# A change to a kernel

A Trainium2 kernel in Tile for eight cores. Each change is traced through the code before it is run; then its result is given, and at the end why.

## The reference

~~~python
import jax, jax.numpy as jnp
from jax import lax
import numpy as np
D_MODEL = 2048
BATCH = 1
SEQ = 512
DEPTH = 1
CHUNK = 64
W_A = D_MODEL // 2
W_B = D_MODEL // 2
D_MIX = W_A + W_B
H_A = 8
D_K = W_A // H_A
D_V = W_A // H_A
CONV_WIDTH = 31
N_IN = 4 * W_A + 3 * W_B
EPS = 1e-6
LB_FLOOR = 1e-30
kernel_name = "hgrn2_conformer_hybrid_trunk"
def rmsnorm(x, g):
    xf = x.astype(jnp.float32)
    y = xf * lax.rsqrt(jnp.mean(xf * xf, axis=-1, keepdims=True) + EPS)
    return (y * g.astype(jnp.float32)).astype(x.dtype)
def layernorm(x, g, b):
    xf = x.astype(jnp.float32)
    mu = jnp.mean(xf, axis=-1, keepdims=True)
    var = jnp.mean(jnp.square(xf - mu), axis=-1, keepdims=True)
    y = (xf - mu) * lax.rsqrt(var + EPS)
    return (y * g.astype(jnp.float32) + b.astype(jnp.float32)).astype(x.dtype)
def layer_lower_bounds(lb_logits):
    p = jax.nn.softmax(lb_logits.astype(jnp.float32), axis=0)
    return jnp.cumsum(p, axis=0) - p[0:1]
def hgrn2_mixer(q, fz, iv, lb, norm_g):
    B, T, _ = q.shape
    nc = T // CHUNK
    def heads(u, d):
        return u.astype(jnp.float32).reshape(B, nc, CHUNK, H_A, d).transpose(1, 0, 3, 2, 4)
    lb_h = lb.astype(jnp.float32).reshape(H_A, 1, D_K)
    zq = heads(q, D_K) * (D_K ** -0.5)
    zf = heads(fz, D_K)
    v = heads(iv, D_V)
    log_lb = jnp.log(jnp.maximum(lb_h, LB_FLOOR))
    log_f = jnp.logaddexp(log_lb, jnp.log1p(-lb_h) + jax.nn.log_sigmoid(zf))
    k = (1.0 - lb_h) * jax.nn.sigmoid(-zf)
    causal = jnp.tril(jnp.ones((CHUNK, CHUNK), dtype=bool))[:, :, None]
    def step(S, inp):
        qc, kc, vc, gc = inp
        b = jnp.cumsum(gc, axis=-2)
        diff = b[..., :, None, :] - b[..., None, :, :]
        decay = jnp.where(causal, jnp.exp(jnp.where(causal, diff, 0.0)), 0.0)
        scores = jnp.einsum('bhtk,bhtsk,bhsk->bhts', qc, decay, kc)
        o = jnp.einsum('bhts,bhsv->bhtv', scores, vc) \
            + jnp.einsum('bhtk,bhkv->bhtv', qc * jnp.exp(b), S)
        b_last = b[..., -1:, :]
        S_new = jnp.exp(b_last[..., 0, :])[..., None] * S \
            + jnp.einsum('bhsk,bhsv->bhkv', kc * jnp.exp(b_last - b), vc)
        return S_new, o
    S0 = jnp.zeros((B, H_A, D_K, D_V), jnp.float32)
    _, o = lax.scan(step, S0, (zq, k, v, log_f))
    o = o.transpose(1, 0, 3, 2, 4).reshape(B, T, H_A, D_V)
    o = o * lax.rsqrt(jnp.mean(o * o, axis=-1, keepdims=True) + EPS) * norm_g.astype(jnp.float32)
    return o.reshape(B, T, W_A).astype(q.dtype)
def conformer_conv(u, ug, dw_k, dw_b, ln_g, ln_b):
    a = u * jax.nn.sigmoid(ug)
    y = lax.conv_general_dilated(
        a, dw_k.astype(a.dtype)[:, None, :],
        window_strides=(1,), padding=[(CONV_WIDTH - 1, 0)],
        dimension_numbers=('NWC', 'WIO', 'NWC'), feature_group_count=W_B)
    y = y + dw_b.astype(y.dtype)
    y = layernorm(y, ln_g, ln_b)
    return jax.nn.silu(y)
def setup_float32(seed: int = 0) -> dict:
    key = jax.random.key(0)
    ks = jax.random.split(key, 12)
    f32 = jnp.float32
    x = jax.random.normal(ks[0], (BATCH, SEQ, D_MODEL), f32)
    pre_norm_g = 1.0 + 0.05 * jax.random.normal(ks[1], (DEPTH, D_MODEL), f32)
    post_norm_g = 1.0 + 0.05 * jax.random.normal(ks[2], (DEPTH, D_MODEL), f32)
    w_in = jax.random.normal(ks[3], (DEPTH, D_MODEL, N_IN), f32) * D_MODEL ** -0.5
    lb_logits = 0.5 * jax.random.normal(ks[4], (DEPTH, W_A), f32)
    hg_norm_g = 1.0 + 0.05 * jax.random.normal(ks[5], (DEPTH, D_V), f32)
    dw_kernel = jax.random.normal(ks[6], (DEPTH, CONV_WIDTH, W_B), f32) * CONV_WIDTH ** -0.5
    dw_bias = 0.02 * jax.random.normal(ks[7], (DEPTH, W_B), f32)
    conv_ln_g = 1.0 + 0.05 * jax.random.normal(ks[8], (DEPTH, W_B), f32)
    conv_ln_b = 0.02 * jax.random.normal(ks[9], (DEPTH, W_B), f32)
    w_out = jax.random.normal(ks[10], (DEPTH, D_MIX, D_MODEL), f32) * D_MIX ** -0.5
    return {"x": x, "pre_norm_g": pre_norm_g, "post_norm_g": post_norm_g, "w_in": w_in,
            "lb_logits": lb_logits, "hg_norm_g": hg_norm_g, "dw_kernel": dw_kernel,
            "dw_bias": dw_bias, "conv_ln_g": conv_ln_g, "conv_ln_b": conv_ln_b, "w_out": w_out}
def reference_float32(x, pre_norm_g, post_norm_g, w_in, lb_logits, hg_norm_g, dw_kernel,
              dw_bias, conv_ln_g, conv_ln_b, w_out):
    lower_bounds = layer_lower_bounds(lb_logits)
    split_pts = [W_A, 2 * W_A, 3 * W_A, 4 * W_A, 4 * W_A + W_B, 4 * W_A + 2 * W_B]
    for l in range(DEPTH):
        h = rmsnorm(x, pre_norm_g[l])
        proj = jnp.einsum('btd,dn->btn', h, w_in[l].astype(h.dtype))
        q, fz, iv, gate_a, u, ug, gate_b = jnp.split(proj, split_pts, axis=-1)
        o_a = hgrn2_mixer(q, fz, iv, lower_bounds[l], hg_norm_g[l]) * jax.nn.silu(gate_a)
        o_b = conformer_conv(u, ug, dw_kernel[l], dw_bias[l], conv_ln_g[l], conv_ln_b[l]) \
            * jax.nn.silu(gate_b)
        mixed = jnp.concatenate([o_a, o_b], axis=-1)
        y = jnp.einsum('btm,md->btd', mixed, w_out[l].astype(mixed.dtype))
        x = x + rmsnorm(y, post_norm_g[l])
    return x
_drawn_inputs = setup_float32
def setup_float32(seed=0):
    import zlib
    import numpy as np
    out = dict(_drawn_inputs(seed))
    spreads = {}
    factors = {'dw_bias': 3.836, 'conv_ln_g': 2.777, 'conv_ln_b': 7.651}
    for name, (base, spread) in spreads.items():
        noise = np.random.default_rng([zlib.crc32(name.encode()), seed]).standard_normal(out[name].shape)
        drawn = base * np.exp(spread * noise) if base else spread * noise
        out[name] = __import__('jax').numpy.asarray(drawn.astype(out[name].dtype))
    for name, factor in factors.items():
        out[name] = (out[name] * factor).astype(out[name].dtype)
    return out
def setup_inputs():
    return {k: jnp.asarray(v).astype(jnp.bfloat16) for k, v in setup_float32(0).items()}
def reference(**inputs):
    out = reference_float32(**{k: v.astype(jnp.float32) for k, v in inputs.items()})
    return jax.tree.map(lambda v: v.astype(jnp.bfloat16), out)
~~~

## The kernel

This version passes the check below. Lines that stand in the diff are not repeated here, as marked.

~~~python
import numpy as np
import ml_dtypes
import concourse.bass as bass
import concourse.tile as tile
from concourse import mybir
F32 = mybir.dt.float32
BF = mybir.dt.bfloat16
U16 = mybir.dt.uint16
ALU = mybir.AluOpType
ACT = mybir.ActivationFunctionType
AX = mybir.AxisListType
P = 128
T = 512
# ... lines 14 to 19 stand in the diff
LEVELS = [1, 2, 4, 8, 16, 32, 64]
GROUPS = [list(range(8))]
G_Q, G_F, G_V, G_GA, G_U, G_UG, G_GB = range(7)
R_LB, R_HG, R_DB, R_LG, R_LBI, R_DW, R_ALL = 16, 17, 18, 19, 20, 21, 52
def input_shard_spec():
    ax = ("core_a", "core_b", "hbm")
    return {
        "lb_logits": (None, ax),
        "dw_kernel": (None, None, ax),
# ... lines 29 to 35 stand in the diff
    masks = []
    for m in LEVELS:
        nb = P // (2 * m)
# ... lines 39 to 55 stand in the diff
    x = ins["x"][0]
# ... lines 57 to 142 stand in the diff
            nc.scalar.activation(ja[:], xt[i][:, 0:1024], ACT.Square, accum_out=st[:, 0:1])
# ... lines 144 to 152 stand in the diff
                ps = pt.tile([P, 4, P], F32, name="tp", tag="pt")
                for k in range(4):
                    nc.tensor.matmul(ps[:, k, :], lhsT=xt[i][:, (kk + k) * P:(kk + k + 1) * P], rhs=dg[:],
                                     start=True, stop=True)
                if (kk // 4) % 2 == 0:
                    nc.vector.tensor_tensor(
                        out=hT[:, kk:kk + 4, i * P:(i + 1) * P], in0=ps[:],
                        in1=vt[:, kk:kk + 4].unsqueeze(2).to_broadcast([P, 4, P]), op=ALU.mult)
                else:
                    for k in range(4):
                        nc.scalar.mul(hT[:, kk + k, i * P:(i + 1) * P], ps[:, k, :], vt[:, kk + k:kk + k + 1])
        def project(g):
            ps = pp.tile([P, T], F32, name="pj", tag="pp")
# ... lines 166 to 221 stand in the diff
            nc.tensor.matmul(dps[:, c, :], lhsT=k0[:, c * P:(c + 1) * P], rhs=q0[:, c * P:(c + 1) * P],
# ... lines 223 to 261 stand in the diff
        kn = wk.tile([P, 3, P], BF, name="kn", bufs=1)
        nc.scalar.copy(kn[:], kn_ps[:])
        ups = pt.tile([P, 3, P], F32, name="ups", tag="pt")
        for c in range(3):
            nc.tensor.matmul(ups[:, c, :], lhsT=kn[:, c, :], rhs=vsb[:, c, :], start=True, stop=True)
        st1 = wk.tile([P, 3, P], F32, name="st1", bufs=1)
        stb = wk.tile([P, 3, P], BF, name="stb", bufs=1)
# ... lines 269 to 275 stand in the diff
            nc.tensor.matmul(ops[:, sl], lhsT=vsb[:, c, :], rhs=S[:, sl], start=True, stop=(c == 0))
            if c:
                nc.tensor.matmul(ops[:, sl], lhsT=stb[:, c - 1, :], rhs=qf[:, sl], start=False, stop=True)
# ... lines 279 to 355 stand in the diff
~~~

## The check

Each version is built for the chip and then run in the instruction-level simulator with its race detector on. The run must end, and the outputs must be finite and agree with the reference within bounds. A version can fail by a data race, a semaphore race, a deadlock, NaN or inf, wrong values, a read of memory that it has not written, or a refusal by the build. The simulator fills memory that was never written with NaN and refuses most reads of bytes that still belong to an earlier tile. Tile gives a tile its slot at its first write; tiles of one tag take their slots in the order in which the code first writes them, while other ready work may be reordered; a deadlock over slots is found when the kernel is built.

## Change 1, to the kernel above

~~~diff
--- before.py
+++ after.py
@@ -14,6 +14,7 @@
 D = 2048
 KT = D // P
 NTT = T // P
+DS = D // 8
 TAPS = 31
 EPS = 1e-6
 LB_FLOOR = 1e-30
@@ -29,7 +30,10 @@
         "dw_bias": (None, ax),
         "conv_ln_g": (None, ax),
         "conv_ln_b": (None, ax),
+        "post_norm_g": (None, ax),
+        "w_out": (None, None, ax),
     }
+C_MASK, C_ONE2, C_ALL = 0, 448, 456
 def _const_tables():
     s = np.arange(P)[:, None]
     ident = np.eye(P, dtype=np.float32)
@@ -39,17 +43,15 @@
         t = np.concatenate([np.arange(j * 2 * m + m, j * 2 * m + 2 * m) for j in range(nb)])[None, :]
         masks.append(((s // (2 * m)) == (t // (2 * m))) & ((s % (2 * m)) < m))
     masks = np.concatenate(masks, axis=1).astype(np.float32)
-    blk8 = ((s // 8) == (s.T // 8)).astype(np.float32) / D
-    sel = np.zeros((P, 2 * P), np.float32)
-    sel[0:16:2, 0:P] = 1.0 / 1024
-    sel[1:16:2, P:] = 1.0 / 1024
-    one2 = np.zeros((P, 4), np.float32)
+    one2 = np.zeros((P, 8), np.float32)
     one2[:, 0] = 1.0
     one2[:, 3] = 1.0
-    onesv = np.full((P, P), 1.0 / P, np.float32)
-    cb = np.concatenate([ident, masks, sel, one2, onesv], axis=1).astype(ml_dtypes.bfloat16)
-    return cb, blk8
-C_ID, C_MASK, C_SEL, C_ONE2, C_ONESV, C_ALL = 0, 128, 128 + 448, 576 + 256, 836, 964
+    one2[:, 4] = 1.0 / P
+    cb = np.concatenate([masks, one2], axis=1).astype(ml_dtypes.bfloat16)
+    sel = np.zeros((16, 2), np.float32)
+    sel[0::2, 0] = 1.0 / 1024
+    sel[1::2, 1] = 1.0 / 1024
+    return ident.astype(ml_dtypes.bfloat16), cb, sel
 def kernel(tc: tile.TileContext, ins: dict, outs: list) -> None:
     nc = tc.nc
     out = outs[0]
@@ -57,86 +59,98 @@
     w_in = ins["w_in"][0]
     w_out = ins["w_out"][0]
     pid = nc.partition_id()
-    cb_np, blk8_np = _const_tables()
+    id_np, cb_np, sel_np = _const_tables()
+    id_d = nc.inline_tensor(id_np, name="idtab")
     cb_d = nc.inline_tensor(cb_np, name="cbtab")
-    blk8_d = nc.inline_tensor(blk8_np, name="blk8tab")
+    sel_d = nc.inline_tensor(sel_np, name="seltab")
     from contextlib import ExitStack
     with ExitStack() as es:
         const = es.enter_context(tc.sbuf_pool(name="const", bufs=1))
         big = es.enter_context(tc.sbuf_pool(name="big", bufs=1))
         wk = es.enter_context(tc.sbuf_pool(name="wk", bufs=2))
-        pp = es.enter_context(tc.psum_pool(name="pp", bufs=3))
+        pp = es.enter_context(tc.psum_pool(name="pp", bufs=2))
         pt = es.enter_context(tc.psum_pool(name="pt", bufs=3))
         po = es.enter_context(tc.psum_pool(name="po", bufs=1))
+        nc.scalar.preload_act_table_set("sigmoid_and_others")
+        xt = [big.tile([P, D], BF, name=f"x{i}") for i in range(NTT)]
+        wg = {g: big.tile([P, KT, P], BF, name=f"w{g}") for g in range(7)}
+        wo = big.tile([P, KT, DS], BF, name="wo")
+        def load_x(i):
+            nc.sync.dma_start(out=xt[i][:], in_=x[i * P:(i + 1) * P, :])
+        def load_w(g):
+            nc.sync.dma_start(
+                out=wg[g][:],
+                in_=w_in[:, bass.ds(pid * P + g * 1024, P)].rearrange("(k p) n -> p k n", p=P))
+        ident_t = const.tile([P, P], BF, name="ident")
+        ident = ident_t[:]
+        vec = const.tile([R_ALL, P], BF, name="vec")
         cb = const.tile([P, C_ALL], BF, name="cb")
-        xt = []
-        for i in range(NTT):
-            t_ = big.tile([P, D], BF, name=f"x{i}")
-            nc.sync.dma_start(out=t_[:], in_=x[i * P:(i + 1) * P, :])
-            xt.append(t_)
-            if i == 0:
-                nc.scalar.dma_start(out=cb[:], in_=cb_d[:, :])
-        vec = const.tile([R_ALL, P], BF, name="vec")
-        nc.scalar.dma_start(out=vec[0:16, :], in_=ins["pre_norm_g"].rearrange("a (k p) -> (a k) p", p=P))
-        nc.gpsimd.dma_start(out=vec[R_LB:R_LB + 1, :], in_=ins["lb_logits"][:, :])
+        sel = const.tile([16, 2], F32, name="sel")
+        gpost = const.tile([P, DS], BF, name="gpost")
+        nc.scalar.dma_start(out=ident, in_=id_d[:, :])
+        nc.gpsimd.dma_start(out=vec[0:16, :], in_=ins["pre_norm_g"].rearrange("a (k p) -> (a k) p", p=P))
+        load_x(0)
+        nc.scalar.dma_start(out=vec[R_LB:R_LB + 1, :], in_=ins["lb_logits"][:, :])
+        nc.scalar.dma_start(out=vec[R_DW:R_DW + TAPS, :], in_=ins["dw_kernel"][0])
         nc.gpsimd.dma_start(out=vec[R_HG:R_HG + 1, :], in_=ins["hg_norm_g"][:, :])
         nc.gpsimd.dma_start(out=vec[R_DB:R_DB + 1, :], in_=ins["dw_bias"][:, :])
         nc.gpsimd.dma_start(out=vec[R_LG:R_LG + 1, :], in_=ins["conv_ln_g"][:, :])
         nc.gpsimd.dma_start(out=vec[R_LBI:R_LBI + 1, :], in_=ins["conv_ln_b"][:, :])
-        nc.scalar.dma_start(out=vec[R_DW:R_DW + TAPS, :], in_=ins["dw_kernel"][0])
-        wg = {}
-        order = [G_UG, G_U, G_F, G_Q, G_V, G_GA, G_GB]
-        for j, g in enumerate(order):
-            t_ = big.tile([P, KT, P], BF, name=f"w{g}")
-            eng = nc.sync
-            eng.dma_start(
-                out=t_[:],
-                in_=w_in[:, bass.ds(pid * P + g * 1024, P)].rearrange("(k p) n -> p k n", p=P),
-            )
-            wg[g] = t_
-        wo = big.tile([P, 2, D], BF, name="wo")
-        for h in range(2):
-            nc.sync.dma_start(out=wo[:, h, :], in_=w_out[bass.ds(pid * P + h * 1024, P), :])
-        gpost = const.tile([P, 256], BF, name="gpost")
-        nc.scalar.dma_start(
-            out=gpost[:],
-            in_=ins["post_norm_g"].rearrange("a (f n) -> a f n", f=8).to_broadcast([16, 8, 256]),
-        )
-        blk8 = const.tile([P, P], F32, name="blk8")
-        nc.scalar.dma_start(out=blk8[:], in_=blk8_d[:, :])
-        xr = const.tile([P, NTT, 256], BF, name="xr")
-        for i in range(NTT):
-            nc.scalar.dma_start(
-                out=xr[:, i, :],
-                in_=x[bass.ds(pid * 16 + i * P, 16), :].rearrange("a (f n) -> a f n", f=8),
-            )
-        ident = cb[:, C_ID:C_ID + P]
-        one2 = cb[:, C_ONE2:C_ONE2 + 4]
-        onesv = cb[:, C_ONESV:C_ONESV + P]
+        load_x(1)
+        load_w(G_F)
+        load_x(2)
+        load_x(3)
+        for g in (G_Q, G_UG, G_U, G_V, G_GA, G_GB):
+            load_w(g)
+            if g == G_Q:
+                nc.sync.dma_start(out=cb[:], in_=cb_d[:, :])
+        nc.sync.dma_start(out=wo[:], in_=w_out.rearrange("(k p) n -> p k n", p=P))
+        nc.sync.dma_start(out=sel[:], in_=sel_d[:, :])
+        nc.sync.dma_start(out=gpost[:], in_=ins["post_norm_g"][:, :].to_broadcast([P, DS]))
+        negh = const.tile([P, 4], F32, name="negh")
+        nc.gpsimd.memset(negh[:], -0.5)
+        euler = const.tile([P, 1], F32, name="euler")
+        nc.gpsimd.memset(euler[:], float(np.e))
+        ones = const.tile([P, P], BF, name="ones")
+        nc.gpsimd.memset(ones[:], 1.0)
+        apad = big.tile([P, T + TAPS - 1], BF, name="apad")
+        nc.gpsimd.memset(apad[:, 0:TAPS - 1], 0.0)
+        kbs = []
+        for li in range(7):
+            kb = big.tile([P, T], BF, name=f"kb{li}")
+            nc.gpsimd.memset(kb[:], 0.0)
+            kbs.append(kb)
+        shall = big.tile([16, T], F32, name="shall")
+        mxa = [big.tile([P, 8, 256], BF, name=f"mxa{h}") for h in range(2)]
+        mxb = [big.tile([P, 8, 256], BF, name=f"mxb{h}") for h in range(2)]
+        fin = [big.tile([P, 8, DS + 2], BF, name=f"fin{i}") for i in range(NTT)]
+        cc = es.enter_context(tc.collective(
+            replica_groups=GROUPS, shared_outs=[t[:] for t in [shall] + mxa + mxb + fin], sems=9))
+        sem_i = [0]
+        def gather(dst, src, pattern):
+            s_ = cc.sems[sem_i[0]]
+            sem_i[0] += 1
+            inc = cc.remote_dma_broadcast_einops(dst[:], src, remote_sem=s_, repeat=pattern)
+            cc.wait_inc(s_, inc, acquire=[dst[:]])
         vps = pt.tile([P, R_ALL], BF, name="vps", tag="pt")
-        nc.tensor.transpose(vps[:], vec[:], cb[0:R_ALL, C_ID:C_ID + R_ALL])
+        nc.tensor.transpose(vps[:], vec[:], ident_t[0:R_ALL, 0:R_ALL])
         vt = const.tile([P, R_ALL], F32, name="vt")
         nc.vector.tensor_copy(vt[:], vps[:])
-        epst = const.tile([P, 1], F32, name="epst")
-        nc.vector.memset(epst[:], EPS)
         lbt = const.tile([P, 6], F32, name="lbt")
         lg = vt[:, R_LB:R_LB + 1]
-        nc.vector.tensor_tensor(out=lbt[:, 0:1], in0=lg, in1=lg, op=ALU.max)
-        nc.vector.tensor_tensor(out=lbt[:, 0:1], in0=lg, in1=lbt[:, 0:1], op=ALU.subtract)
-        nc.scalar.activation(lbt[:, 1:2], lbt[:, 0:1], ACT.Exp)
-        nc.vector.reciprocal(lbt[:, 2:3], lbt[:, 1:2])
-        nc.vector.tensor_tensor(out=lbt[:, 1:2], in0=lbt[:, 1:2], in1=lbt[:, 2:3], op=ALU.mult)
-        nc.vector.tensor_tensor(out=lbt[:, 3:4], in0=lbt[:, 1:2], in1=lbt[:, 1:2], op=ALU.subtract)
         oml = lbt[:, 4:5]
         lbf = lbt[:, 5:6]
-        nc.vector.tensor_scalar(oml, lbt[:, 3:4], -1.0, 1.0, ALU.mult, ALU.add)
-        nc.vector.tensor_scalar(lbf, lbt[:, 3:4], LB_FLOOR, None, ALU.max)
-        diag = big.tile([P, TAPS, P], BF, name="diag")
-        for k in range(TAPS):
-            eng = nc.gpsimd if k % 2 else nc.vector
-            eng.tensor_scalar(diag[:, k, :], ident, vt[:, R_DW + k:R_DW + k + 1], None, ALU.mult)
+        def lower_bound():
+            nc.vector.tensor_tensor(out=lbt[:, 0:1], in0=lg, in1=lg, op=ALU.max)
+            nc.vector.tensor_tensor(out=lbt[:, 0:1], in0=lg, in1=lbt[:, 0:1], op=ALU.subtract)
+            nc.gpsimd.tensor_tensor(out=lbt[:, 1:2], in0=euler[:], in1=lbt[:, 0:1], op=ALU.pow)
+            nc.vector.reciprocal(lbt[:, 2:3], lbt[:, 1:2])
+            nc.vector.tensor_tensor(out=lbt[:, 1:2], in0=lbt[:, 1:2], in1=lbt[:, 2:3], op=ALU.mult)
+            nc.vector.tensor_tensor(out=lbt[:, 3:4], in0=lbt[:, 1:2], in1=lbt[:, 1:2], op=ALU.subtract)
+            nc.vector.tensor_scalar(oml, lbt[:, 3:4], -1.0, 1.0, ALU.mult, ALU.add)
+            nc.vector.tensor_scalar(lbf, lbt[:, 3:4], LB_FLOOR, None, ALU.max)
         hT = big.tile([P, KT, T], BF, name="hT")
-        for i in range(NTT):
+        def transposed(i):
             st = wk.tile([P, 4], F32, name="st", bufs=4)
             ja = wk.tile([P, 1024], BF, name="ja")
             jb = wk.tile([P, 1024], BF, name="jb")
@@ -144,9 +158,9 @@
             nc.vector.scalar_tensor_tensor(
                 jb[:], xt[i][:, 1024:2048], 1.0, xt[i][:, 1024:2048], ALU.mult, ALU.mult,
                 accum_out=st[:, 1:2])
-            nc.vector.tensor_scalar(st[:, 2:3], st[:, 0:1], st[:, 1:2], 1.0 / D, ALU.add, ALU.mult)
-            nc.scalar.activation(st[:, 3:4], st[:, 2:3], ACT.Sqrt, bias=epst[:, 0:1])
-            nc.vector.reciprocal(st[:, 3:4], st[:, 3:4])
+            nc.vector.tensor_tensor(out=st[:, 2:3], in0=st[:, 0:1], in1=st[:, 1:2], op=ALU.add)
+            nc.vector.tensor_scalar(st[:, 2:3], st[:, 2:3], 1.0 / D, EPS, ALU.mult, ALU.add)
+            nc.gpsimd.tensor_tensor(out=st[:, 3:4], in0=st[:, 2:3], in1=negh[:, 0:1], op=ALU.pow)
             dg = wk.tile([P, P], BF, name="dg")
             nc.vector.tensor_scalar(dg[:], ident, st[:, 3:4], None, ALU.mult)
             for kk in range(0, KT, 4):
@@ -166,56 +180,76 @@
             for k in range(KT):
                 nc.tensor.matmul(ps[:], lhsT=wg[g][:, k, :], rhs=hT[:, k, :], start=(k == 0), stop=(k == KT - 1))
             return ps
-        apad = big.tile([P, T + TAPS - 1], BF, name="apad")
-        nc.gpsimd.memset(apad[:, 0:TAPS - 1], 0.0)
+        fps = pp.tile([P, T], F32, name="fps", tag="pp")
+        def project_f(i):
+            sl = slice(i * P, (i + 1) * P)
+            for k in range(KT):
+                nc.tensor.matmul(fps[:, sl], lhsT=wg[G_F][:, k, :], rhs=hT[:, k, sl],
+                                 start=(k == 0), stop=(k == KT - 1))
+        transposed(0)
+        transposed(1)
+        lower_bound()
+        project_f(0)
+        project_f(1)
+        transposed(2)
+        project_f(2)
+        transposed(3)
+        project_f(3)
+        diag = big.tile([P, TAPS, P], BF, name="diag")
+        def taps(lo, hi):
+            for k in range(lo, min(hi, TAPS)):
+                nc.gpsimd.tensor_scalar(diag[:, k, :], ident, vt[:, R_DW + k:R_DW + k + 1], None, ALU.mult)
+        ps = fps
+        sf = wk.tile([P, T], F32, name="sf", bufs=1)
+        snf = wk.tile([P, T], F32, name="snf", bufs=1)
+        nc.scalar.activation(snf[:], ps[:], ACT.Sigmoid, scale=-1.0)
+        nc.scalar.activation(sf[:], ps[:], ACT.Sigmoid)
+        Km = wk.tile([P, T], F32, name="Km", bufs=1)
+        nc.vector.tensor_scalar(Km[:], snf[:], oml, None, ALU.mult)
+        f = wk.tile([P, T], F32, name="f", bufs=1)
+        nc.vector.tensor_scalar(f[:], sf[:], oml, lbf, ALU.mult, ALU.add)
+        k0 = wk.tile([P, T], BF, name="k0", bufs=1)
+        nc.gpsimd.tensor_copy(k0[:], Km[:])
+        tots = [f]
+        for li, m in enumerate(LEVELS):
+            nb = T // (2 * m)
+            tv = tots[-1][:].rearrange("p (b two) -> p b two", two=2)
+            kv = Km[:].rearrange("p (b two m) -> p b two m", two=2, m=m)
+            kbv = kbs[li][:].rearrange("p (b two m) -> p b two m", two=2, m=m)
+            nc.gpsimd.tensor_copy(kbv[:, :, 0, :], kv[:, :, 0, :])
+            nc.vector.tensor_tensor(out=kv[:, :, 0, :], in0=kv[:, :, 0, :],
+                                    in1=tv[:, :, 1:2].to_broadcast([P, nb, m]), op=ALU.mult)
+            ntot = wk.tile([P, nb], F32, name=f"tot{li}", bufs=1)
+            nc.vector.tensor_tensor(out=ntot[:], in0=tv[:, :, 0], in1=tv[:, :, 1], op=ALU.mult)
+            tots.append(ntot)
+            taps(li * 5, li * 5 + 5)
+        tot = tots[-1]
+        kf = wk.tile([P, T], BF, name="kf", bufs=1)
+        nc.gpsimd.tensor_copy(kf[:], Km[:])
+        ps = project(G_Q)
+        qs = wk.tile([P, T], F32, name="qs", bufs=1)
+        nc.scalar.mul(qs[:], ps[:], float(P) ** -0.5)
+        q0 = wk.tile([P, T], BF, name="q0", bufs=1)
+        nc.scalar.copy(q0[:], qs[:])
+        Qm = wk.tile([P, T], F32, name="Qm", bufs=1)
+        nc.vector.tensor_tensor(out=Qm[:], in0=qs[:], in1=f[:], op=ALU.mult)
+        qbs = []
+        for li, m in enumerate(LEVELS):
+            nb = T // (2 * m)
+            qv = Qm[:].rearrange("p (b two m) -> p b two m", two=2, m=m)
+            tv = tots[li][:].rearrange("p (b two) -> p b two", two=2)
+            qb = wk.tile([P, T // 2], BF, name=f"qb{li}", bufs=1)
+            nc.scalar.copy(qb[:].rearrange("p (b m) -> p b m", m=m), qv[:, :, 1, :])
+            nc.vector.tensor_tensor(out=qv[:, :, 1, :], in0=qv[:, :, 1, :],
+                                    in1=tv[:, :, 0:1].to_broadcast([P, nb, m]), op=ALU.mult)
+            qbs.append(qb)
+        qf = wk.tile([P, T], BF, name="qf", bufs=1)
+        nc.scalar.copy(qf[:], Qm[:])
         ps = project(G_UG)
         sug = wk.tile([P, T], F32, name="sug", bufs=1)
         nc.scalar.activation(sug[:], ps[:], ACT.Sigmoid)
         ps = project(G_U)
         nc.vector.tensor_tensor(out=apad[:, TAPS - 1:], in0=ps[:], in1=sug[:], op=ALU.mult)
-        ps = project(G_F)
-        sf = wk.tile([P, T], F32, name="sf", bufs=1)
-        snf = wk.tile([P, T], F32, name="snf", bufs=1)
-        nc.scalar.activation(sf[:], ps[:], ACT.Sigmoid)
-        nc.scalar.activation(snf[:], ps[:], ACT.Sigmoid, scale=-1.0)
-        f = wk.tile([P, T], F32, name="f", bufs=1)
-        nc.vector.tensor_scalar(f[:], sf[:], oml, lbf, ALU.mult, ALU.add)
-        Km = wk.tile([P, T], F32, name="Km", bufs=1)
-        nc.vector.tensor_scalar(Km[:], snf[:], oml, None, ALU.mult)
-        k0 = wk.tile([P, T], BF, name="k0", bufs=1)
-        nc.gpsimd.tensor_copy(k0[:], Km[:])
-        cps = pp.tile([P, T], F32, name="cps", tag="pp")
-        for k in range(TAPS):
-            nc.tensor.matmul(cps[:], lhsT=diag[:, k, :], rhs=apad[:, k:k + T], start=(k == 0), stop=(k == TAPS - 1))
-        yb = big.tile([P, T], BF, name="yb")
-        ysq = wk.tile([P, T], BF, name="ysq", bufs=1)
-        nc.scalar.activation(yb[:], cps[:], ACT.Identity, bias=vt[:, R_DB:R_DB + 1])
-        nc.scalar.activation(ysq[:], cps[:], ACT.Square, bias=vt[:, R_DB:R_DB + 1])
-        sps = pt.tile([2, T], F32, name="sps", tag="pt")
-        nc.tensor.matmul(sps[:], lhsT=one2[:, 0:2], rhs=yb[:], start=True, stop=False)
-        nc.tensor.matmul(sps[:], lhsT=one2[:, 2:4], rhs=ysq[:], start=False, stop=True)
-        shl = big.tile([2, 2 * T], BF, name="shl")
-        nc.scalar.copy(shl[:, 0:T], sps[:])
-        nc.vector.tensor_tensor(out=shl[:, T:], in0=sps[:], in1=shl[:, 0:T], op=ALU.subtract)
-        shall = big.tile([16, 2 * T], BF, name="shall")
-        with tc.collective(replica_groups=GROUPS, shared_outs=[shall[:]], sems=1) as cc:
-            (recv,) = cc.sems
-            inc = cc.remote_dma_broadcast_einops(shall[:], shl[:], remote_sem=recv, repeat="R p f -> S (R p) f")
-            cc.wait_inc(recv, inc, acquire=[shall[:]])
-        ps = project(G_Q)
-        qs = wk.tile([P, T], F32, name="qs", bufs=1)
-        nc.scalar.mul(qs[:], ps[:], float(P) ** -0.5)
-        q0 = wk.tile([P, T], BF, name="q0", bufs=1)
-        nc.gpsimd.tensor_copy(q0[:], qs[:])
-        Qm = wk.tile([P, T], F32, name="Qm", bufs=1)
-        nc.vector.tensor_tensor(out=Qm[:], in0=qs[:], in1=f[:], op=ALU.mult)
-        vps4 = pp.tile([P, NTT, P], F32, name="vps4", tag="pp")
-        for i in range(NTT):
-            for k in range(KT):
-                nc.tensor.matmul(vps4[:, i, :], lhsT=hT[:, k, i * P:(i + 1) * P], rhs=wg[G_V][:, k, :],
-                                 start=(k == 0), stop=(k == KT - 1))
-        vsb = big.tile([P, NTT, P], BF, name="vsb")
-        nc.scalar.copy(vsb[:], vps4[:])
         S = big.tile([P, T], BF, name="S")
         dps = pt.tile([P, NTT, P], F32, name="dps", tag="pt")
         for c in range(NTT):
@@ -223,39 +257,24 @@
                              start=True, stop=True)
         nc.vector.tensor_tensor(out=S[:].rearrange("p (c t) -> p c t", c=NTT), in0=dps[:],
                                 in1=ident.unsqueeze(1).to_broadcast([P, NTT, P]), op=ALU.mult)
-        tot = f
         for li, m in enumerate(LEVELS):
-            nb = T // (2 * m)
-            qv = Qm[:].rearrange("p (b two m) -> p b two m", two=2, m=m)
-            kv = Km[:].rearrange("p (b two m) -> p b two m", two=2, m=m)
-            qb = wk.tile([P, T // 2], BF, name=f"qb{li}", bufs=1)
-            kb = wk.tile([P, T], BF, name=f"kb{li}", bufs=1)
-            kbv = kb[:].rearrange("p (b two m) -> p b two m", two=2, m=m)
-            nc.gpsimd.memset(kb[:], 0.0)
-            nc.scalar.copy(qb[:].rearrange("p (b m) -> p b m", m=m), qv[:, :, 1, :])
-            nc.gpsimd.tensor_copy(kbv[:, :, 0, :], kv[:, :, 0, :])
             lps = pt.tile([P, NTT, 64], F32, name="lps", tag="pt")
             for c in range(NTT):
-                nc.tensor.matmul(lps[:, c, :], lhsT=kb[:, c * P:(c + 1) * P], rhs=qb[:, c * 64:(c + 1) * 64],
-                                 start=True, stop=True)
+                nc.tensor.matmul(lps[:, c, :], lhsT=kbs[li][:, c * P:(c + 1) * P],
+                                 rhs=qbs[li][:, c * 64:(c + 1) * 64], start=True, stop=True)
             sv = S[:].rearrange("p (c b two m) -> p c b two m", c=NTT, two=2, m=m)
             mk = cb[:, C_MASK + li * 64:C_MASK + (li + 1) * 64].bitcast(U16)
             mk = mk.rearrange("p (b m) -> p b m", m=m)
             for c in range(NTT):
                 nc.vector.copy_predicated(sv[:, c, :, 1, :], mk,
                                           lps[:, c, :].rearrange("p (b m) -> p b m", m=m))
-            tv = tot[:].rearrange("p (b two) -> p b two", two=2)
-            nc.vector.tensor_tensor(out=qv[:, :, 1, :], in0=qv[:, :, 1, :],
-                                    in1=tv[:, :, 0:1].to_broadcast([P, nb, m]), op=ALU.mult)
-            nc.vector.tensor_tensor(out=kv[:, :, 0, :], in0=kv[:, :, 0, :],
-                                    in1=tv[:, :, 1:2].to_broadcast([P, nb, m]), op=ALU.mult)
-            ntot = wk.tile([P, nb], F32, name=f"tot{li}", bufs=1)
-            nc.vector.tensor_tensor(out=ntot[:], in0=tv[:, :, 0], in1=tv[:, :, 1], op=ALU.mult)
-            tot = ntot
-        qf = wk.tile([P, T], BF, name="qf", bufs=1)
-        kf = wk.tile([P, T], BF, name="kf", bufs=1)
-        nc.scalar.copy(qf[:], Qm[:])
-        nc.gpsimd.tensor_copy(kf[:], Km[:])
+        vps4 = pp.tile([P, NTT, P], F32, name="vps4", tag="pp")
+        for i in range(NTT):
+            for k in range(KT):
+                nc.tensor.matmul(vps4[:, i, :], lhsT=hT[:, k, i * P:(i + 1) * P], rhs=wg[G_V][:, k, :],
+                                 start=(k == 0), stop=(k == KT - 1))
+        vsb = big.tile([P, NTT, P], BF, name="vsb")
+        nc.scalar.copy(vsb[:], vps4[:])
         kn_ps = pt.tile([P, 3, P], BF, name="kn_ps", tag="pt")
         for c in range(3):
             nc.tensor.transpose(kn_ps[:, c, :], kf[:, c * P:(c + 1) * P], ident)
@@ -269,7 +288,7 @@
         nc.vector.tensor_copy(st1[:, 0, :], ups[:, 0, :])
         nc.vector.scalar_tensor_tensor(st1[:, 1, :], st1[:, 0, :], tot[:, 1:2], ups[:, 1, :], ALU.mult, ALU.add)
         nc.vector.scalar_tensor_tensor(st1[:, 2, :], st1[:, 1, :], tot[:, 2:3], ups[:, 2, :], ALU.mult, ALU.add)
-        nc.vector.tensor_copy(stb[:], st1[:])
+        nc.gpsimd.tensor_copy(stb[:], st1[:])
         ops = po.tile([P, T], F32, name="ops")
         for c in range(NTT):
             sl = slice(c * P, (c + 1) * P)
@@ -279,77 +298,103 @@
         ps = project(G_GA)
         sga = wk.tile([P, T], F32, name="sga", bufs=1)
         nc.scalar.activation(sga[:], ps[:], ACT.Sigmoid)
-        nc.vector.tensor_tensor(out=sga[:], in0=ps[:], in1=sga[:], op=ALU.mult)
+        nc.vector.scalar_tensor_tensor(sga[:], ps[:], vt[:, R_HG:R_HG + 1], sga[:], ALU.mult, ALU.mult)
         osq = wk.tile([P, T], BF, name="osq", bufs=1)
         nc.scalar.activation(osq[:], ops[:], ACT.Square)
-        ops2 = pt.tile([P, T], F32, name="ops2", tag="pt")
-        nc.tensor.matmul(ops2[:], lhsT=onesv, rhs=osq[:], start=True, stop=True)
-        orr = wk.tile([P, T], F32, name="orr", bufs=1)
-        nc.scalar.activation(orr[:], ops2[:], ACT.Sqrt, bias=epst[:, 0:1])
-        nc.vector.reciprocal(orr[:], orr[:])
-        nc.vector.tensor_tensor(out=orr[:], in0=ops[:], in1=orr[:], op=ALU.mult)
-        mixa = big.tile([P, T], BF, name="mixa")
-        nc.vector.scalar_tensor_tensor(mixa[:], orr[:], vt[:, R_HG:R_HG + 1], sga[:], ALU.mult, ALU.mult)
+        onum = wk.tile([P, T], F32, name="onum", bufs=1)
+        nc.vector.tensor_tensor(out=onum[:], in0=ops[:], in1=sga[:], op=ALU.mult)
+        oms = pt.tile([P, NTT], F32, name="oms", tag="pt")
+        for i in range(NTT):
+            nc.tensor.matmul(oms[:, i:i + 1], lhsT=osq[:, i * P:(i + 1) * P], rhs=cb[:, C_ONE2 + 4:C_ONE2 + 5],
+                             start=True, stop=True)
+        orr = wk.tile([P, 2 * NTT], F32, name="orr", bufs=1)
+        nc.vector.tensor_scalar(orr[:, 0:4], oms[:], EPS, None, ALU.add)
+        nc.gpsimd.tensor_tensor(out=orr[:, 4:8], in0=orr[:, 0:4], in1=negh[:], op=ALU.pow)
+        odg = wk.tile([P, NTT, P], BF, name="odg", bufs=1)
+        rbc = pt.tile([P, T], F32, name="rbc", tag="pt")
+        for i in range(NTT):
+            nc.vector.tensor_scalar(odg[:, i, :], ident, orr[:, 4 + i:5 + i], None, ALU.mult)
+            nc.tensor.matmul(rbc[:, i * P:(i + 1) * P], lhsT=ones[:], rhs=odg[:, i, :], start=True, stop=True)
+        mixa = [big.tile([P, 256], BF, name=f"mixa{h}") for h in range(2)]
+        for h in range(2):
+            nc.vector.tensor_tensor(out=mixa[h][:], in0=onum[:, h * 256:(h + 1) * 256],
+                                    in1=rbc[:, h * 256:(h + 1) * 256], op=ALU.mult)
+        cps = pp.tile([P, T], F32, name="cps", tag="pp")
+        for k in range(TAPS):
+            nc.tensor.matmul(cps[:], lhsT=diag[:, k, :], rhs=apad[:, k:k + T], start=(k == 0), stop=(k == TAPS - 1))
+        yb = big.tile([P, T], BF, name="yb")
+        ysq = wk.tile([P, T], BF, name="ysq", bufs=1)
+        nc.scalar.activation(yb[:], cps[:], ACT.Identity, bias=vt[:, R_DB:R_DB + 1])
+        nc.scalar.activation(ysq[:], cps[:], ACT.Square, bias=vt[:, R_DB:R_DB + 1])
+        sps = pt.tile([2, T], F32, name="sps", tag="pt")
+        nc.tensor.matmul(sps[:], lhsT=cb[:, C_ONE2:C_ONE2 + 2], rhs=yb[:], start=True, stop=False)
+        nc.tensor.matmul(sps[:], lhsT=cb[:, C_ONE2 + 2:C_ONE2 + 4], rhs=ysq[:], start=False, stop=True)
+        shl = big.tile([2, T], F32, name="shl")
+        nc.vector.tensor_copy(shl[:], sps[:])
+        for h in range(2):
+            gather(mxa[h], mixa[h][:], "R p f -> S p R f")
+        gather(shall, shl[:], "R p f -> S (R p) f")
         ps = project(G_GB)
         sgb = wk.tile([P, T], F32, name="sgb", bufs=1)
         nc.scalar.activation(sgb[:], ps[:], ACT.Sigmoid)
         nc.vector.tensor_tensor(out=sgb[:], in0=ps[:], in1=sgb[:], op=ALU.mult)
-        mps = pt.tile([P, T], F32, name="mps", tag="pt")
-        eps_ = pt.tile([P, T], F32, name="eps_", tag="pt")
-        for tgt, o in ((mps, 0), (eps_, P)):
-            for h in range(2):
-                nc.tensor.matmul(tgt[:], lhsT=cb[0:16, C_SEL + o:C_SEL + o + P], rhs=shall[:, h * T:(h + 1) * T],
-                                 start=(h == 0), stop=(h == 1))
-        var = wk.tile([P, T], F32, name="var", bufs=1)
-        nc.scalar.activation(var[:], mps[:], ACT.Square)
-        nc.vector.tensor_tensor(out=var[:], in0=eps_[:], in1=var[:], op=ALU.subtract)
-        nc.vector.tensor_scalar(var[:], var[:], 0.0, None, ALU.max)
-        nc.scalar.activation(var[:], var[:], ACT.Sqrt, bias=epst[:, 0:1])
-        nc.vector.reciprocal(var[:], var[:])
+        yps = [po.tile([P, 2, DS], F32, name=f"yps{h}") for h in range(2)]
+        def y_half(i, src, o):
+            for k in range(8):
+                nc.tensor.matmul(yps[i // 2][:, i % 2, :], lhsT=src[i // 2][:, k, (i % 2) * P:(i % 2 + 1) * P],
+                                 rhs=wo[:, o + k, :], start=(o + k == 0 and i % 2 == 0), stop=(o + k == 15))
+        for i in range(NTT):
+            y_half(i, mxa, 0)
+        lst = pt.tile([P, NTT, 2], F32, name="lst", tag="pt")
+        for i in range(NTT):
+            nc.tensor.matmul(lst[:, i, :], lhsT=shall[:, i * P:(i + 1) * P], rhs=sel[:], start=True, stop=True)
+        lv = wk.tile([P, 6, NTT], F32, name="lv", bufs=1)
+        nc.vector.tensor_copy(lv[:, 0:2, :].rearrange("p a b -> p b a"), lst[:])
+        nc.vector.tensor_tensor(out=lv[:, 2, :], in0=lv[:, 0, :], in1=lv[:, 0, :], op=ALU.mult)
+        nc.vector.tensor_tensor(out=lv[:, 2, :], in0=lv[:, 1, :], in1=lv[:, 2, :], op=ALU.subtract)
+        nc.vector.tensor_scalar(lv[:, 2, :], lv[:, 2, :], 0.0, EPS, ALU.max, ALU.add)
+        nc.gpsimd.tensor_tensor(out=lv[:, 3, :], in0=lv[:, 2, :], in1=negh[:], op=ALU.pow)
+        nc.vector.tensor_tensor(out=lv[:, 4, :], in0=lv[:, 0, :], in1=lv[:, 3, :], op=ALU.mult)
+        ldg = wk.tile([P, 2, NTT, P], BF, name="ldg", bufs=1)
+        lr = pt.tile([P, T], F32, name="lr", tag="pt")
+        lm = pt.tile([P, T], F32, name="lm", tag="pt")
+        for i in range(NTT):
+            nc.vector.tensor_scalar(ldg[:, 0, i, :], ident, lv[:, 3, i:i + 1], None, ALU.mult)
+            nc.tensor.matmul(lr[:, i * P:(i + 1) * P], lhsT=ones[:], rhs=ldg[:, 0, i, :], start=True, stop=True)
+            nc.vector.tensor_scalar(ldg[:, 1, i, :], ident, lv[:, 4, i:i + 1], None, ALU.mult)
+            nc.tensor.matmul(lm[:, i * P:(i + 1) * P], lhsT=ones[:], rhs=ldg[:, 1, i, :], start=True, stop=True)
         yn = wk.tile([P, T], F32, name="yn", bufs=1)
-        nc.vector.tensor_tensor(out=yn[:], in0=yb[:], in1=mps[:], op=ALU.subtract)
-        nc.vector.tensor_tensor(out=yn[:], in0=yn[:], in1=var[:], op=ALU.mult)
-        nc.vector.tensor_scalar(yn[:], yn[:], vt[:, R_LG:R_LG + 1], vt[:, R_LBI:R_LBI + 1], ALU.mult, ALU.add)
         sy = wk.tile([P, T], F32, name="sy", bufs=1)
-        nc.scalar.activation(sy[:], yn[:], ACT.Sigmoid)
-        nc.vector.tensor_tensor(out=sy[:], in0=sy[:], in1=yn[:], op=ALU.mult)
-        mixb = big.tile([P, T], BF, name="mixb")
-        nc.vector.tensor_tensor(out=mixb[:], in0=sy[:], in1=sgb[:], op=ALU.mult)
-        for i in range(NTT):
-            ysb = big.tile([P, D], BF, name=f"ysb{i}")
-            for d in range(4):
-                ps = pp.tile([P, 512], F32, name="yp", tag="pp")
-                nc.tensor.matmul(ps[:], lhsT=mixa[:, i * P:(i + 1) * P], rhs=wo[:, 0, d * 512:(d + 1) * 512],
-                                 start=True, stop=False)
-                nc.tensor.matmul(ps[:], lhsT=mixb[:, i * P:(i + 1) * P], rhs=wo[:, 1, d * 512:(d + 1) * 512],
-                                 start=False, stop=True)
-                if d % 2:
-                    nc.vector.tensor_copy(ysb[:, d * 512:(d + 1) * 512], ps[:])
-                else:
-                    nc.scalar.copy(ysb[:, d * 512:(d + 1) * 512], ps[:])
-            yr = big.tile([P, 256], BF, name=f"yr{i}")
-            with tc.collective(replica_groups=GROUPS, shared_outs=[yr[:]], shared_ins=[ysb[:]], sems=1) as cc:
-                (recv,) = cc.sems
-                inc = cc.remote_dma_broadcast_einops(
-                    yr[:], ysb[:], remote_sem=recv, reduce="R (S p) (f n) -> S (p f) n",
-                    op=ALU.add, sizes={"p": 16, "f": 8})
-                cc.wait_inc(recv, inc, acquire=[yr[:]], acquire_for_writing=[ysb[:]])
-            ss = wk.tile([P, 2], F32, name="ss", bufs=4)
-            jq = wk.tile([P, 256], F32, name="jq")
-            nc.vector.scalar_tensor_tensor(jq[:], yr[:], 1.0, yr[:], ALU.mult, ALU.mult, accum_out=ss[:, 0:1])
-            sp = pt.tile([P, 1], F32, name="sp", tag="pt")
-            nc.tensor.matmul(sp[:], lhsT=blk8[:], rhs=ss[:, 0:1], start=True, stop=True)
-            nc.scalar.activation(ss[:, 1:2], sp[:], ACT.Sqrt, bias=epst[:, 0:1])
-            nc.vector.reciprocal(ss[:, 1:2], ss[:, 1:2])
-            nc.vector.scalar_tensor_tensor(jq[:], yr[:], ss[:, 1:2], gpost[:], ALU.mult, ALU.mult)
-            fo = big.tile([P, 256], BF, name=f"fo{i}")
-            nc.vector.tensor_tensor(out=fo[:], in0=jq[:], in1=xr[:, i, :], op=ALU.add)
-            fin = big.tile([P, 8, 256], BF, name=f"fin{i}")
-            with tc.collective(replica_groups=GROUPS, shared_outs=[fin[:]], sems=1) as cc:
-                (recv,) = cc.sems
-                inc = cc.remote_dma_broadcast_einops(fin[:], fo[:], remote_sem=recv, repeat="R p n -> S p R n")
-                cc.wait_inc(recv, inc, acquire=[fin[:]])
-            for r in range(8):
-                nc.sync.dma_start(
-                    out=out[0, i * P + r * 16:i * P + (r + 1) * 16, :].rearrange("a (f n) -> a f n", f=8),
-                    in_=fin[:, r, :])
+        mixb = [big.tile([P, 256], BF, name=f"mixb{h}") for h in range(2)]
+        for h in range(2):
+            sl = slice(h * 256, (h + 1) * 256)
+            nc.vector.tensor_tensor(out=yn[:, sl], in0=yb[:, sl], in1=lr[:, sl], op=ALU.mult)
+            nc.vector.tensor_tensor(out=yn[:, sl], in0=yn[:, sl], in1=lm[:, sl], op=ALU.subtract)
+            nc.scalar.activation(sy[:, sl], yn[:, sl], ACT.Sigmoid, scale=vt[:, R_LG:R_LG + 1],
+                                 bias=vt[:, R_LBI:R_LBI + 1])
+            nc.vector.tensor_scalar(yn[:, sl], yn[:, sl], vt[:, R_LG:R_LG + 1], vt[:, R_LBI:R_LBI + 1],
+                                    ALU.mult, ALU.add)
+            nc.vector.tensor_tensor(out=yn[:, sl], in0=yn[:, sl], in1=sgb[:, sl], op=ALU.mult)
+            nc.vector.tensor_tensor(out=mixb[h][:], in0=yn[:, sl], in1=sy[:, sl], op=ALU.mult)
+            gather(mxb[h], mixb[h][:], "R p f -> S p R f")
+        for i in range(NTT):
+            y_half(i, mxb, 8)
+            yv = yps[i // 2][:, i % 2, :]
+            ys = big.tile([P, DS + 2], BF, name=f"ys{i}")
+            jq = wk.tile([P, DS], BF, name="jq")
+            nc.scalar.activation(jq[:], yv, ACT.Square, accum_out=ys[:, DS:DS + 2].bitcast(F32))
+            nc.vector.tensor_tensor(out=ys[:, 0:DS], in0=yv, in1=gpost[:], op=ALU.mult)
+            gather(fin[i], ys[:], "R p f -> S p R f")
+            ss = wk.tile([P, 4], F32, name="ss", bufs=4)
+            nc.vector.tensor_reduce(ss[:, 0:1], fin[i][:, :, DS:DS + 2].bitcast(F32).rearrange("p r a -> p (r a)"),
+                                    axis=AX.X, op=ALU.add)
+            nc.vector.tensor_scalar(ss[:, 1:2], ss[:, 0:1], 1.0 / D, EPS, ALU.mult, ALU.add)
+            nc.gpsimd.tensor_tensor(out=ss[:, 2:3], in0=ss[:, 1:2], in1=negh[:, 0:1], op=ALU.pow)
+            fo = big.tile([P, 8, DS], BF, name=f"fo{i}")
+            xv = xt[i][:].rearrange("p (r n) -> p r n", r=8)
+            nc.scalar.mul(fo[:, 4:8, :], fin[i][:, 4:8, 0:DS], ss[:, 2:3])
+            nc.vector.scalar_tensor_tensor(fo[:, 0:4, :], fin[i][:, 0:4, 0:DS], ss[:, 2:3], xv[:, 0:4, :],
+                                           ALU.mult, ALU.add)
+            nc.gpsimd.tensor_tensor(out=fo[:, 4:6, :], in0=fo[:, 4:6, :], in1=xv[:, 4:6, :], op=ALU.add)
+            nc.vector.tensor_tensor(out=fo[:, 6:8, :], in0=fo[:, 6:8, :], in1=xv[:, 6:8, :], op=ALU.add)
+            nc.sync.dma_start(out=out[0, i * P:(i + 1) * P, :], in_=fo[:].rearrange("p r n -> p (r n)"))
~~~

### Trace

1. The diff by hunk.
 - Constants: `DS = D // 8` = 256. Shard specs are added for `post_norm_g` and `w_out`. Tables are rebuilt: `cb` has 456 columns, `sel` is F32 [16,2].
 - Setup: `pp` goes from 3 to 2 slots. The load order is new. `negh`, `euler`, `ones` and zeroed `kbs` are added. One collective has 9 shared tiles and 9 semaphores.
 - Norm: `Sqrt` gives way to `pow` on GpSimd. `lower_bound()` becomes a function.
 - Projections: `project_f` works by token tile into `fps`. The K and Q level loops are split, keeping `tots`, `kbs`, `qbs`.
 - Mixer tail: `oms`, `odg`, `rbc` replace `ops2`. `mixa` is split into halves and gathered.
 - Output: `yps` holds the full contraction for 256 columns per core. `ys` carries a packed F32 sum. `fin` and `fo` change shape.

2. PSUM budget. `pp` takes 2 banks and `pt` takes 3. `po` has names `ops`, `yps0`, `yps1` at one buffer each, so 3. The sum is 8. `yps` is 2*256*4 = 2048 bytes, exactly one bank.

3. Does the shared start flag in `yps` break sums? `start=(o + k == 0 and i % 2 == 0)`. For i=0, k=0 the flag clears the bits of the whole bank and writes columns 0..255. For i=1, k=0 there is no start; columns 256..511 have clear bits, so the write overwrites, and k=1..7 add. The second half runs with o=8, no start, so by the bits alone it adds, since they are set. The Trainium skill's PSUM page names this idiom: first flag only on the first matmul in the bank, later groups in disjoint columns. Both groups wait on the same `mxa[0]` and `wo`, so code order ranks i=0 first. For i=2,3 the same holds in `yps1`. By the bits alone, the sums are intact.

4. Reads between groups in one bank: after `y_half(0, mxb, 8)`, ScalarE and VectorE read columns 0..255, then TensorE writes 256..511. Tile orders any two engines on the same bank of one tile, so no collision arises.

5. `fps`: `start=(k == 0)` per 128-column slice. Slice 0 runs its 16 matmuls to the end before slice 1 starts; a clear then touches only bits of finished columns, while data stays. `oms`, `rbc`, `lst`, `lr`, `lm` are single-matmul groups, so clears are harmless there.

6. Level split. K loop, li=0: `kbs[0]` copies even elements of `Km`, then `Km` is multiplied by `tv[:, :, 1:2]` of `f`; `tots[1]` has 256 entries. li=3 (m=8): nb=32, `tots[3]` has 64, paired into 32. li=6: nb=4, `tots[7]` has 4, so `tot[:, 1:2]` and `tot[:, 2:3]` exist. Q loop uses `tots[li]`, the value the old loop held as `tot` at that level. `f` is one-buffered and not rewritten. The other half of each `kb` is zero from the early `memset`. `taps(0,5)` through `taps(30,35)` capped at 31 write all of `diag` before `cps`.

7. Unwritten bytes. `vec` rows 0..15, 16, 17, 18, 19, 20 and 21..51 all have a DMA before the transpose. `lv` rows 0 to 4 are written before their reads. `orr` 0:4 then 4:8 likewise. `apad` 0:30 and 30: are both written. `ys` 0:256 comes from VectorE and 256:258 from ScalarE, so the gather reads whole rows.

8. Packed sum alignment: `ys[:, DS:DS + 2].bitcast(F32)` starts at byte 512. In `fin` rank r starts at 516r, the sum at 516r+512, always a multiple of 4; the F32 view has step 129 and count 8. Finite BF data are read only from columns 0:DS; the sum bytes are read as F32.

9. Semaphores. Gathers: two `mxa`, one `shall`, two `mxb`, four `fin`, 9 in all; each takes its own `cc.sems[sem_i[0]]`. No two gathers' increments meet one wait. Each `wait_inc` acquires its `dst`. Could a peer write a destination too early? Each shared tile has its own name in `big` with one buffer, with no earlier user of those bytes, and one gather only.

10. Index sense. `mxa[h][p, R, f]` holds channel R*128+p; `wo[p, k, n]` holds row k*128+p, with o=8 for rows from 1024. Token slice `(i % 2) * P` of half i//2 matches. `fin` rank r gives output columns 256r.., matching `xv`. `shall` row 2R+p puts sums on even rows and squares on odd, as `sel` has it.

11. Maths. `onum * rbc` is o*silu(gate)*g times the token's inverse root, made by `ones` times a diagonal. Layer norm: `yb*lr - lm` with `lm` mean times inverse root. `sy` takes sigmoid of scaled `yn` before `yn` is overwritten, a write-after-read Tile orders. `pow` arguments are at least EPS, positive. `euler` to the power 0 gives 1, then `lbt[:, 3:4]` = 0, oml 1, as before. `ss` uses 1/D over eight partial sums.

12. Legality. No GpSimd operand lies in PSUM: `pow`, copies, taps and adds use SBUF. Each two-input VectorE op has at most one PSUM tensor: `ps` with `sga`, `ops` with `sga`, `yb` with `lr`, `yv` with `gpost`. F32 pairs meet in `lst`. All start at partition 0. The GpSimd `pow` and table preload calls are not spelled out by the Trainium skill; nothing printed contradicts them.

13. Slots. `pp` first writes: fps, Q, UG, U, vps4, GA, cps, GB. Each earlier tile is read by instructions that need no later `pp` tile; for GB, `GA` frees after `sga`. `pt`: oms, rbc, sps, lst, lr, lm; lr needs oms's slot or later, whose readers are earlier. No cycle.

14. Space: `big` about 146,500 bytes, `wk` about 52,600, `const` about 2,600, total near 201,700. The SBUF page gives about 208 KiB, 212,992 bytes. It fits with 11 KB over.

15. Weighing: no fault followed to a failure. The riskiest new access is the flagless first write of `yps` columns 256..511, closed by the whole-bank clear at `o + k == 0 and i % 2 == 0`. The residue of doubt is the builder's acceptance of `pow` and of one long-open collective. A pass is forecast.

Verdict before the run: it passes the check (chance of passing: 80 in 100).

### Result

The version produced NaN or inf.

~~~text
concourse.bass_interp.WorkerFailure: Worker process crashed during simulation: 1 (exit code 1), 2 (exit code 1), 3 (exit code 1), 4 (exit code 1), 5 (exit code 1), 6 (exit code 1), 7 (exit code 1), 8 (exit code 1)
Worker 1 raised bass_rust.NonfiniteError: ys0_955 has 1 nan elements, 0.0030281007751937986%
(The other workers' errors are in this exception's `raised`, and on stderr.)
~~~

## Why change 1 failed

Another version passed the same check. Against the failing version (the hunks that bear on the fault; 6 others are left out):

~~~diff
--- before.py
+++ after.py
@@ -123,7 +123,7 @@
         shall = big.tile([16, T], F32, name="shall")
         mxa = [big.tile([P, 8, 256], BF, name=f"mxa{h}") for h in range(2)]
         mxb = [big.tile([P, 8, 256], BF, name=f"mxb{h}") for h in range(2)]
-        fin = [big.tile([P, 8, DS + 2], BF, name=f"fin{i}") for i in range(NTT)]
+        fin = [big.tile([P, 8, DS // 2 + 1], F32, name=f"fin{i}") for i in range(NTT)]
         cc = es.enter_context(tc.collective(
             replica_groups=GROUPS, shared_outs=[t[:] for t in [shall] + mxa + mxb + fin], sems=9))
         sem_i = [0]
@@ -379,21 +380,21 @@
             gather(mxb[h], mixb[h][:], "R p f -> S p R f")
         for i in range(NTT):
             y_half(i, mxb, 8)
-            yv = yps[i // 2][:, i % 2, :]
-            ys = big.tile([P, DS + 2], BF, name=f"ys{i}")
+            yv = yps[i][:]
+            ys = big.tile([P, DS // 2 + 1], F32, name=f"ys{i}")
             jq = wk.tile([P, DS], BF, name="jq")
-            nc.scalar.activation(jq[:], yv, ACT.Square, accum_out=ys[:, DS:DS + 2].bitcast(F32))
-            nc.vector.tensor_tensor(out=ys[:, 0:DS], in0=yv, in1=gpost[:], op=ALU.mult)
+            nc.scalar.activation(jq[:], yv, ACT.Square, accum_out=ys[:, DS // 2:])
+            nc.vector.tensor_tensor(out=ys[:, 0:DS // 2].bitcast(BF), in0=yv, in1=gpost[:], op=ALU.mult)
             gather(fin[i], ys[:], "R p f -> S p R f")
             ss = wk.tile([P, 4], F32, name="ss", bufs=4)
-            nc.vector.tensor_reduce(ss[:, 0:1], fin[i][:, :, DS:DS + 2].bitcast(F32).rearrange("p r a -> p (r a)"),
+            nc.vector.tensor_reduce(ss[:, 0:1], fin[i][:, :, DS // 2],
                                     axis=AX.X, op=ALU.add)
             nc.vector.tensor_scalar(ss[:, 1:2], ss[:, 0:1], 1.0 / D, EPS, ALU.mult, ALU.add)
             nc.gpsimd.tensor_tensor(out=ss[:, 2:3], in0=ss[:, 1:2], in1=negh[:, 0:1], op=ALU.pow)
             fo = big.tile([P, 8, DS], BF, name=f"fo{i}")
             xv = xt[i][:].rearrange("p (r n) -> p r n", r=8)
-            nc.scalar.mul(fo[:, 4:8, :], fin[i][:, 4:8, 0:DS], ss[:, 2:3])
-            nc.vector.scalar_tensor_tensor(fo[:, 0:4, :], fin[i][:, 0:4, 0:DS], ss[:, 2:3], xv[:, 0:4, :],
+            nc.scalar.mul(fo[:, 4:8, :], fin[i][:, 4:8, 0:DS // 2].bitcast(BF), ss[:, 2:3])
+            nc.vector.scalar_tensor_tensor(fo[:, 0:4, :], fin[i][:, 0:4, 0:DS // 2].bitcast(BF), ss[:, 2:3], xv[:, 0:4, :],
                                            ALU.mult, ALU.add)
             nc.gpsimd.tensor_tensor(out=fo[:, 4:6, :], in0=fo[:, 4:6, :], in1=xv[:, 4:6, :], op=ALU.add)
             nc.vector.tensor_tensor(out=fo[:, 6:8, :], in0=fo[:, 6:8, :], in1=xv[:, 6:8, :], op=ALU.add)
~~~

The message counts 1 NaN in `ys0`. A `[P, DS + 2]` BF tile has 128 × 258 = 33,024 elements, and 1/33,024 = 0.0030281 %, so the tile is judged as bf16.

`accum_out=ys[:, DS:DS + 2].bitcast(F32)` puts an fp32 sum of squares into the last two bf16 columns. Its upper half reads as a finite bf16, but its lower half is 16 arbitrary mantissa bits. About 254 of 65,536 patterns are bf16 NaNs, so 128 rows give about 0.5 expected.

`gather(fin[i], ys[:], ...)` then reads all 258 columns as BF. That read likely raised the error, though the message names no instruction. A true NaN sum is ruled out: a NaN in `yps` would also reach columns `0:DS` of that row, giving more than one.

The repair types `ys` and `fin` as F32 and bitcasts the data half to BF. The sum is then judged as fp32. Paired bf16 data read as fp32 takes its exponent from a finite element. The bytes do not change, so this silences the check. The deciding rule, a finiteness test in the dtype of the view through which an operand is read, agrees with the message's percentage, which fits the bf16 element count; the message does not state the rule.

On a chip the same-dtype copy moves bytes and the sum is read only as F32, so only the checker objects.

The trace in hindsight. Step 8 went wrong: "Finite BF data are read only from columns 0:DS; the sum bytes are read as F32." It examined only the packed sum's alignment and the consumers of `fin`. Step 7 had already written "so the gather reads whole rows", and `gather(fin[i], ys[:], ...)` passes the tile as BF, packed columns included. Nobody asked what the low half of an fp32 value looks like through the bf16 view that the gather reads, in a check that rejects NaN. `ys = big.tile([P, DS + 2], BF, ...)` beside the `bitcast(F32)` showed it before the run.

Step 15 placed the remaining doubt on `pow` and the long-open collective, neither of which the message concerns. The shared-bank start flag in steps 3 and 15 is not implicated by the message; the repair gives each `yps` its own tile too. The space sum in step 14 holds: `big` recounts to about 146,400 bytes.

To carry over. When a change packs fp32 values into a bf16 tile through a bitcast and then sends the whole tile under its bf16 type, check the low half-words as bf16, since a finiteness check in the dtype of the view read can meet NaN patterns there.
